# A change to a kernel

A Trainium2 kernel in Tile. Each change is traced through the code before it is run; then its result is given, and at the end why.

## The inputs

From the reference program:

~~~python
D_MODEL = 1024
BATCH = 1
SEQ = 512
DEPTH = 1
D_MIX = D_MODEL
D_LRU = D_MIX // 2
LRU_BLOCKS = 8
LRU_BLOCK = D_LRU // LRU_BLOCKS
CONV_WIDTH = 4
LRU_C = 8.0
N_HEADS = 8
N_KV_HEADS = 2
GQA_GROUP = N_HEADS // N_KV_HEADS
HEAD_DIM = (D_MIX - D_LRU) // N_HEADS
D_ATTN = N_HEADS * HEAD_DIM
WINDOW = 128
BLOCK_Q = 128
D_FF = 2816
RMS_EPS = 1e-6
D_IN = 2 * D_LRU + (N_HEADS + 2 * N_KV_HEADS) * HEAD_DIM
MASK_VALUE = -1e30
kernel_name = "hybrid_rglru_swa_sink_macaron"
_drawn_inputs = setup_inputs
def setup_inputs(seed: int = 0) -> dict:
    key = jax.random.key(seed)
    ks = jax.random.split(key, 32)
    f32 = jnp.float32
    def nrm(k, shape, scale):
        return jax.random.normal(k, shape, f32) * scale
    def gain(k, n):
        return 1.0 + 0.05 * jax.random.normal(k, (DEPTH, n), f32)
    u = jax.random.uniform(ks[13], (DEPTH, D_LRU), f32, 0.9, 0.999)
    return {
        "x": jax.random.normal(ks[0], (BATCH, SEQ, D_MODEL), f32),
        "ffn1_pre_g": gain(ks[1], D_MODEL),
        "ffn1_w_gu": nrm(ks[2], (DEPTH, D_MODEL, 2 * D_FF), D_MODEL ** -0.5),
        "ffn1_w_down": nrm(ks[3], (DEPTH, D_FF, D_MODEL), D_FF ** -0.5),
        "ffn1_post_g": gain(ks[4], D_MODEL),
        "mix_pre_g": gain(ks[5], D_MODEL),
        "w_in": nrm(ks[6], (DEPTH, D_MODEL, D_IN), D_MODEL ** -0.5),
        "conv_w": nrm(ks[7], (DEPTH, CONV_WIDTH, D_LRU), CONV_WIDTH ** -0.5),
        "conv_b": nrm(ks[8], (DEPTH, D_LRU), 0.01),
        "w_rg": nrm(ks[9], (DEPTH, LRU_BLOCKS, LRU_BLOCK, LRU_BLOCK), LRU_BLOCK ** -0.5),
        "b_rg": nrm(ks[10], (DEPTH, D_LRU), 0.01),
        "w_ig": nrm(ks[11], (DEPTH, LRU_BLOCKS, LRU_BLOCK, LRU_BLOCK), LRU_BLOCK ** -0.5),
        "b_ig": nrm(ks[12], (DEPTH, D_LRU), 0.01),
        "lru_lambda": jnp.log(u) - jnp.log1p(-u),
        "sinks": nrm(ks[14], (DEPTH, N_HEADS), 1.0),
        "g_lru_out": gain(ks[15], D_LRU),
        "g_attn_out": gain(ks[16], D_ATTN),
        "w_o": nrm(ks[17], (DEPTH, D_MIX, D_MODEL), D_MIX ** -0.5),
        "mix_post_g": gain(ks[18], D_MODEL),
        "ffn2_pre_g": gain(ks[19], D_MODEL),
        "ffn2_w_gu": nrm(ks[20], (DEPTH, D_MODEL, 2 * D_FF), D_MODEL ** -0.5),
        "ffn2_w_down": nrm(ks[21], (DEPTH, D_FF, D_MODEL), D_FF ** -0.5),
        "ffn2_post_g": gain(ks[22], D_MODEL),
    }
def setup_inputs(seed=0):
    import zlib
    import numpy as np
    out = dict(_drawn_inputs(seed))
    spreads = {}
    factors = {'conv_b': 2.778, 'b_rg': 39.638, 'b_ig': 28.127, 'ffn2_post_g': 3.582}
    for name, (base, spread) in spreads.items():
        noise = np.random.default_rng([zlib.crc32(name.encode()), seed]).standard_normal(out[name].shape)
        drawn = base * np.exp(spread * noise) if base else spread * noise
        out[name] = __import__('jax').numpy.asarray(drawn.astype(out[name].dtype))
    for name, factor in factors.items():
        out[name] = (out[name] * factor).astype(out[name].dtype)
    return out
~~~

## The kernel

This version passes the check below. Parts that the changes do not touch are left out, as marked.

~~~python
from contextlib import ExitStack
import concourse.bass as bass
import concourse.tile as tile
from concourse import mybir
from concourse.masks import make_identity
from concourse._compat import with_exitstack
F32 = mybir.dt.float32
F32R = mybir.dt.float32r
U8 = mybir.dt.uint8
AF = mybir.ActivationFunctionType
ALU = mybir.AluOpType
AX = mybir.AxisListType
P = 128
T = 512
NB = T // P
D = 1024
KD = D // P
F = 2816
FC = F // P
C = 512
KC = C // P
HD = 64
EPS = 1e-6
LRU_C = 8.0
MASK_VALUE = -1e30
NT2K = 38
NW = 8
NWS = 6
NRAW = 5
CLASSIC1, CLASSIC2 = 4, 6
PUMPS = [(2, 1)] * 8 + [(2, 0), (1, 0), (4, 0)]
FILLS = {1: 4, 2: 5, 4: 5, 5: 5, 7: 5}
WARM = 6
AHEAD = 4
LATE = 3
BEFORE = 1
ROWS = [
    ("ffn1_post_g", KD), ("mix_pre_g", KD), ("mix_post_g", KD), ("ffn2_pre_g", KD),
    ("conv_w", 4 * KC), ("conv_b", KC), ("b_rg", KC), ("b_ig", KC), ("lru_lambda", KC),
    ("g_lru_out", KC), ("g_attn_out", KC),
]
class Weights:
    def __init__(self):
        self.raws, self.tiles, self.left, self.units = [], {}, [], []
        self.loaded = self.rounded = self.split = self.taken = 0
        self.ready, self.todo, self.owed = {}, [], []
    def raw(self, load):
        self.raws.append(load)
        self.left.append(0)
        return len(self.raws) - 1
    def unit(self, raw, cast, low, pre=None, first=False):
        self.units.append((raw, cast, low, pre, first))
        self.left[raw] += 1
    def load(self, n=1):
        for _ in range(n):
            self.load_one()
    def load_one(self):
        if self.loaded < len(self.raws):
            self.tiles[self.loaded] = self.raws[self.loaded]()
            self.loaded += 1
    def round(self):
# ... lines 62 to 67 left out
    def fill(self, n, early=False):
        while self.split < min(self.taken + n, len(self.units)):
# ... lines 70 to 77 left out
            if not self.left[raw]:
                if self.owed:
                    self.owed.pop(0)()
                else:
                    self.load()
# ... lines 83 to 97 left out
def tile_layer(ctx: ExitStack, tc: tile.TileContext, out: bass.AP, **ins: bass.AP):
    nc = tc.nc
    pe, dve, act, pool, sync = nc.tensor, nc.vector, nc.scalar, nc.gpsimd, nc.sync
    const = ctx.enter_context(tc.tile_pool(name="const", bufs=1))
    big = ctx.enter_context(tc.tile_pool(name="big", bufs=1))
# ... lines 103 to 109 left out
    ALL = slice(0, T)
    HALF = [slice(0, T // 2), slice(T // 2, T)]
    HALF_D = [slice(0, T), slice(T, D)]
# ... lines 113 to 115 left out
    def t2k(name, dt=F32):
        return big.tile([P, T], dt, tag="t2k", name=name, bufs=NT2K)
# ... lines 118 to 124 left out
        return big.tile([P, T], F32, tag="R", name=name)
# ... lines 126 to 129 left out
    W = Weights()
    w1, w2, w_in, w_o = ins["ffn1_w_gu"], ins["ffn2_w_gu"], ins["w_in"], ins["w_o"]
# ... lines 132 to 144 left out
    class Shared:
        parts = slice(0, KD // 2), slice(KD // 2, KD)
        def tensor_sub(self, lo, x, hi):
            for eng, ks in zip((dve, pool), self.parts):
                eng.tensor_sub(lo[:, ks], x[:, ks], hi[:, ks])
# ... lines 150 to 153 left out
    def add_unit(r, part, nk, c, name, low=dve):
        def two(t, like):
            return t.rearrange("p k (i d) -> p k i d", i=2) if len(like.shape) == 4 else t
        def cast(raw):
            x, (hi, lo) = part(raw), w_tiles(nk, c, name)
            for ks in shared.parts if low is shared else [slice(0, nk)]:
                act.copy(two(hi, x)[:, ks], x[:, ks])
            return hi, lo
        def take_low(raw, hi, lo):
            x = part(raw)
# ... lines 164 to 170 left out
    def add_gate_up(w_gu, f, name):
        g, u = (add_cols(w_gu[:, :, o:o + F], f, KD, f"{name}{s}", 0, (dve, dve) if f else (dve if s == "g" else pool, pool))
                for s, o in (("g", 0), ("u", F)))
# ... lines 174 to 176 left out
    def add_quad(w_gu, f, name):
        half = slice(0, D // 2), slice(D // 2, D)
        srcs = [[w_gu[0, ks, o + f * P:o + (f + 2) * P] for o in (0, F)] for ks in half]
# ... lines 180 to 184 left out
        def unit(block, n, pre=None):
            def cast(raw):
                assert ry < W.loaded
                hi, lo = w_tiles(4, 2 * P, f"{name}{n}{f}_")
                act.copy(hi, of(block))
# ... lines 190 to 202 left out
    def add_octo(w_gu, f, name):
        def srcs(half, q):
            r = half * (D // 2) + q * 2 * P
            return [w_gu[0, r:r + 2 * P, o + f * P:o + (f + 4) * P] for o in (0, F)]
# ... lines 207 to 210 left out
        def unit(block, n, pre=None):
            def cast(raw):
                hi, lo = w_tiles(2, T, f"{name}{n}{f}_")
                act.copy(hi, of(block))
# ... lines 215 to 229 left out
    def add_seven_down(wd, f, name):
        rx, ry = (W.raw(lambda i=i: load_raw([wd[0, (f + k) * P:(f + k + 2) * P, HALF_D[i]] for k in (0, 2)], 2, D, f"{name}{'yx'[i]}d{f}_")) for i in (1, 0))
        first, second = HALF_D
        b11, b21, b12, b22 = (ry, first), (ry, second), (rx, first), (rx, second)
        def of(block):
            return W.tiles[block[0]][:, :, block[1]]
        def unit(block, n, pre=None):
            def cast(raw):
                hi, lo = w_tiles(2, T, f"{name}d{n}{f}_")
                act.copy(hi, of(block))
# ... lines 240 to 255 left out
    for add in add_pair([w1[0, :, o + P:o + 2 * P] for o in (0, F)], KD, "second", (dve, pool)):
        add()
    GROUPS1 = [(0, 4), (4, 8), (8, 12), (12, 16), (16, 22)]
    for g, (f0, f1) in enumerate(GROUPS1):
        if g == 0:
            for f in range(2, f1, 2):
                add_gate_up(w1, f, "a")
# ... lines 263 to 267 left out
        else:
            add_octo(w1, f0, "a")
# ... lines 270 to 273 left out
            add_quad(w1, f0 + 4, "a")
# ... lines 275 to 310 left out
        add_octo(w2, f0, "b")
        add_seven_down(ins["ffn2_w_down"], GROUPS2[g - 1][0] if g > 1 else 2, "b")
    def add_rows(f):
        r = W.raw(lambda: load_raw([ins["ffn2_w_down"][0, f * P:(f + 2) * P, :]], 2, D, f"br{f}"))
        for dh, sl in enumerate(HALF_D):
            def cast(raw, dh=dh, sl=sl):
                hi, lo = w_tiles(2, T, f"br{f}{dh}")
                act.activation(hi, raw[:, :, sl], AF.Copy, scale=-1.0 if dh else 1.0)
                return hi, lo
            def low(raw, hi, lo, dh=dh, sl=sl):
                if dh:
                    dve.scalar_tensor_tensor(lo, raw[:, :, sl], -1.0, hi.bitcast(F32), op0=ALU.mult, op1=ALU.subtract)
                else:
                    dve.tensor_sub(lo, raw[:, :, sl], hi.bitcast(F32))
            W.unit(r, cast, low)
    for f in range(f0, f1, 2):
        add_rows(f)
    def rows_of(name):
        a = ins[name]
        return a[0].rearrange("w (c p) -> (w c) p", p=P) if name == "conv_w" else a[0].rearrange("(c p) -> c p", p=P)
    xn = [[t2k(f"xn{b}{hf}") for hf in range(2)] for b in range(NB)]
    rows_t = t2k("rows")
    g1rows = rows_t[:KD, P:2 * P]
    first_raw = {}
    def load_x(half, hf):
        for b in (2 * half, 2 * half + 1):
            sync.dma_start(xn[b][hf], ins["x"][0, b * P:(b + 1) * P, hf * T:(hf + 1) * T])
    for i in range(2):
        load_x(0, i)
        for o in (0, F):
            r = first_raw[o, i] = t2k(f"first{o}{i}").rearrange("p (k c) -> p k c", k=4)
            sync.dma_start(r, w1[0, i * T:(i + 1) * T, o:o + P].rearrange("(k p) c -> p k c", p=P))
    W.load()
    for i in range(2):
        load_x(1, i)
    n_rows = sum(n for _, n in ROWS)
    rows = rows_t[:n_rows, :P]
    col_of, r0 = {}, 0
    W.load()
    for name, n in ROWS:
        if name in ("b_rg", "b_ig"):
            j = name == "b_ig"
            for i, nm in enumerate(("b_rg", "b_ig")):
                sync.dma_start(rows[r0:r0 + n, SIDE[(i + j) % 2]], rows_of(nm)[:, SIDE[j]])
        else:
            sync.dma_start(rows[r0:r0 + n, :], rows_of(name))
        col_of[name] = (r0, n)
        r0 += n
    sinks = const.tile([P, 8], F32, name="sinks")
    sync.dma_start(sinks, ins["sinks"][0:1, :].to_broadcast([P, 8]))
    ident = const.tile([P, P], F32, name="ident")
    make_identity(nc, ident)
    pool.dma_start(g1rows, rows_of("ffn1_pre_g"))
    def filled(name, w, value):
        t = const.tile([P, w], F32, name=name)
        dve.memset(t, value)
        return t
    ones = const.tile([P, P], F32R, name="ones")
    dve.memset(ones.bitcast(F32), 1.0)
    mean_d = filled("mean_d", 1, 1.0 / D)
    mean_c = filled("mean_c", 1, 1.0 / C)
    eps = filled("eps", 1, EPS)
    eps4 = filled("eps4", 1, 4 * EPS)
    dummy = const.tile([P, 1], F32, name="dummy")
    def preload(func):
        act.activation(dummy, eps, func)
    cols = const.tile([P, n_rows], F32, name="cols")
    half_g = const.tile([P, KD], F32, name="half_g")
    nsink = const.tile([P, 8], F32, name="nsink")
    def colrange(name):
        lo, n = col_of[name]
        return cols[:, lo:lo + n]
    def col(name, i):
        return colrange(name)[:, i:i + 1]
    def make_cols():
        cols_ps = bank("cols_ps")
        pe.transpose(cols_ps[:, :n_rows], rows, ident[:n_rows, :n_rows])
        dve.tensor_copy(cols, cols_ps[:, :n_rows])
        dve.tensor_scalar(half_g, colrange("ffn1_post_g"), 0.5, None, op0=ALU.mult)
        dve.tensor_scalar(nsink, sinks, -1.0, None, op0=ALU.mult)
    def mm3(ps, w, k, x, start, stop):
        (hi, lo), (xh, xl) = w, x
        pe.matmul(ps, hi[:, k, :], xh, start=start, stop=False)
        pe.matmul(ps, hi[:, k, :], xl, start=False, stop=False)
        pe.matmul(ps, lo[:, k, :], xh, start=False, stop=stop)
    def product(w, xs, sl=ALL, name="", hooks=()):
        ps = bank(name)
        hooks = dict(hooks)
        for k, x in enumerate(xs):
            if k in hooks:
                hooks[k]()
            mm3(ps[:, sl], w, k, [t[:, sl] for t in x], k == 0, k == len(xs) - 1)
        return ps
    def k_high(ws, banks, xs, sl, ks, goes_on=False):
        for k in ks:
            xh = xs[k][0][:, sl]
            for (hi, lo), ps in zip(ws, banks):
                pe.matmul(ps[:, sl], hi[:, k, :], xh, start=k == 0 and not goes_on, stop=False, skip_group_check=True)
                pe.matmul(ps[:, sl], lo[:, k, :], xh, start=False, stop=False, skip_group_check=True)
    def k_low(ws, banks, xs, sl, by_k=False):
        n = len(xs)
        each = [(w, k) for k in range(n) for w in zip(ws, banks)] if by_k else [(w, k) for w in zip(ws, banks) for k in range(n)]
        for ((hi, _), ps), k in each:
            pe.matmul(ps[:, sl], hi[:, k, :], xs[k][1][:, sl], start=False, stop=k == n - 1, skip_group_check=True)
    def square(src, sl, name, scale=1.0):
        sq = wt(f"sq_{name}")[:, sl]
# ... lines 417 to 419 left out
    class InvRms:
        def __init__(self, accs, mean, half, name, eps=eps):
            self.accs, self.mean, self.half, self.name, self.eps = accs, mean, half, name, eps
        def stats(self):
            self.ps = ps = bank(f"rms_{self.name}")
            self.dg = []
            for i in range(2):
                b = 2 * self.half + i
                for j, a in enumerate(self.accs):
                    pe.matmul(ps[:, i:i + 1], a[:, b * P:(b + 1) * P], self.mean, start=j == 0, stop=j == len(self.accs) - 1)
            self.invert(ps[:, :2])
        def invert(self, ms, scale=1.0):
# ... lines 432 to 437 left out
            factors, w = [rs], ones.bitcast(F32)
            if split:
# ... lines 440 to 443 left out
                factors, w = [rs, low], ones
            t = wt(f"dg_{n}", T, F32R if split else F32)
            for sl, r in zip(HALF, factors):
                dve.tensor_tensor(t[:, sl].rearrange("p (a b) -> p a b", a=2), ident.unsqueeze(1).to_broadcast([P, 2, P]),
                                  r.unsqueeze(2).to_broadcast([P, 2, P]), op=ALU.mult)
                self.dg.append((w, t[:, sl]))
        def spread(self):
            o = self.ps[:, T // 2:]
            for i, (w, d) in enumerate(self.dg):
                pe.matmul(o, w, d, start=i == 0, stop=i == len(self.dg) - 1)
            return o
    class InvRmsRows:
        def __init__(self, acc, mean, name):
            self.acc, self.mean, self.name = acc, mean, name
        def stats(self):
            self.ps = ps = bank(f"rms_{self.name}")
            for b in range(NB):
                pe.matmul(ps[:, b:b + 1], self.acc[:, b * P:(b + 1) * P], self.mean, start=True, stop=True)
            self.invert(ps[:, :NB])
        def invert(self, ms, scale=1.0):
# ... lines 464 to 471 left out
            for d, r in zip(self.dg, (rs, low)):
                dve.tensor_tensor(v4(d), ident.unsqueeze(1).to_broadcast([P, NB, P]), r.unsqueeze(2).to_broadcast([P, NB, P]), op=ALU.mult)
        def spread(self):
            for i, d in enumerate(self.dg):
                pe.matmul(self.ps, ones, d, start=i == 0, stop=i == 1)
            return self.ps
    def stream():
        xs = [wpool.tile([P, 4 * T], F32, tag="raw", name=f"xT{i}", bufs=NRAW) for i in range(2)]
        return xs, [x[:, c * T:(c + 1) * T] for x in xs for c in range(4)]
    x_tiles, xT = stream()
    xT_hbm = [hbm.tile([P, 4 * T], F32, name=f"xT_hbm{i}") for i in range(2)]
    def x_parts(name):
        return [(t2k(f"xh_{name}{c}", F32R), t2k(f"xl_{name}{c}", F32R)) for c in range(KD)]
    def x_high(x, src, gain, sl):
        act.activation(x[0][:, sl], src, AF.Copy, scale=gain)
    def x_low(x, src, gain, sl):
        dve.scalar_tensor_tensor(x[1][:, sl], src, gain, x[0].bitcast(F32)[:, sl], op0=ALU.mult, op1=ALU.subtract)
# ... lines 489 to 495 left out
    class Next:
# ... lines 497 to 504 left out
        def high(self, c, h):
            x_high(self.xs[c], xT[c][:, HALF[h]], col(self.pre, c), HALF[h])
        def low(self, c, sl):
            x_low(self.xs[c], xT[c][:, sl], col(self.pre, c), sl)
        def sum_squares(self):
            for c in range(KD):
                if c == 0:
                    act.activation(self.acc, xT[c], AF.Square)
                else:
                    dve.tensor_add(self.acc, self.acc, square(xT[c], ALL, f"n{self.name}{c}"))
        def stats(self):
            self.rms.stats()
        def spread(self):
            if self.R is None:
                self.R = big.tile([P, T], F32, tag="R", name=f"R_{self.name}")
                act.copy(self.R, self.rms.spread())
        def sums(self, k):
            n = f"{self.name}{k}"
            xa, xb, t13, t24 = (wt(f"{s}_{n}") for s in ("xa", "xb", "ta", "tb"))
            b11 = t2k(f"b11_{n}", F32R)
            highs = [t2k(f"{s}h_{n}", F32R) for s in ("b2", "t13", "t24")]
            for x, c in ((xa, k), (xb, k + 4)):
                dve.scalar_tensor_tensor(x, xT[c], self.gain(c), self.R, op0=ALU.mult, op1=ALU.mult)
            (al, ar), (bl, br), (t1, t3), (t2, t4) = (sides(x) for x in (xa, xb, t13, t24))
            act.copy(in_turn(b11[:, HALF[0]]), dealt(xa, slice(0, 1)))
            dve.tensor_sub(t1, ar, al)
            dve.tensor_sub(t3, br, ar)
            dve.tensor_sub(t2, br, t1)
            dve.tensor_sub(t4, bl, t2)
            for h, x in zip(highs, (xb, t13, t24)):
                act.copy(in_turn(h), dealt(x))
            self.made = n, xa, b11, highs, (xb, t13, t24)
        def lows(self, k):
            n, xa, b11, highs, xs = self.made
            l, r = HALF
            dve.tensor_sub(in_turn(b11[:, r]), dealt(xa, slice(0, 1)), in_turn(b11.bitcast(F32)[:, l]))
            self.t["b11", k] = b11[:, l], b11[:, r]
            for s, h, x, names in zip(("b2", "t13", "t24"), highs, xs, (("b21", "b22"), ("t1", "t3"), ("t2", "t4"))):
                lo = t2k(f"{s}l_{n}", F32R)
                dve.tensor_sub(in_turn(lo), dealt(x), in_turn(h.bitcast(F32)))
                for i, m in enumerate(names):
                    self.t[m, k] = h[:, HALF[i]], lo[:, HALF[i]]
    class Residual:
# ... lines 548 to 552 left out
        def chunk(self, c, ps, part=None, eng=pool, first=None):
            if part is not None:
                (dve.tensor_sub if c >= KD // 2 else dve.tensor_add)(part, ps, part)
            else:
                part = t2k(f"y_{self.name}{c}")
                dve.tensor_copy(part, ps)
            self.ys[c] = part
            self.two = self.two or eng is not pool
            acc = self.acc if eng is pool else self.acc2
            if (c == 0) if first is None else first:
                act.activation(acc, part, AF.Square)
            else:
                eng.tensor_add(acc, acc, square(part, ALL, f"{self.name}{c}"))
        def late(self, c, ps, part, h):
            sl = HALF[h]
            if part is not None:
                self.ys[c] = part
                (dve.tensor_sub if c >= KD // 2 else dve.tensor_add)(part[:, sl], ps[:, sl], part[:, sl])
            else:
                if self.ys[c] is None:
                    self.ys[c] = t2k(f"y_{self.name}{c}")
                dve.tensor_copy(self.ys[c][:, sl], ps[:, sl])
        def late_square(self, c, h):
            self.sq = square(self.ys[c][:, HALF[h]], HALF[h], f"{self.name}{c}{h}")
        def late_add(self, h, first):
            sl = HALF[h]
            if first and not self.two:
                dve.tensor_add(self.acc2[:, sl], self.acc[:, sl], self.sq)
                return
            if first:
                dve.tensor_add(self.acc2[:, sl], self.acc2[:, sl], self.acc[:, sl])
            dve.tensor_add(self.acc2[:, sl], self.acc2[:, sl], self.sq)
        def scale(self, c, h, bc):
            y = self.ys[c][:, HALF[h]]
            dve.scalar_tensor_tensor(y, y, self.gain(c), bc, op0=ALU.mult, op1=ALU.mult)
        def add(self, c, h):
            sl = HALF[h]
            (pool if c % 2 else dve).tensor_add(xT[c][:, sl], self.ys[c][:, sl], xT[c][:, sl])
    def boundary(res, late, xs, parts, nxt, name):
        for i, (c, w) in enumerate(late):
            b = product(w, xs, HALF[0], f"{name}y{c}0")
# ... lines 594 to 597 left out
        def steps(ks, h, bc):
            for k in ks:
                res.scale(k, h, bc)
            for k in ks:
                res.add(k, h)
            for k in ks:
                nxt.high(k, h)
        bcs = [None, None]
        def spread(h):
            bcs[h] = res.rms[h].spread()
        def spread_a():
            spread(0)
            steps((0, 1), 0, bcs[0])
        n = len(xs)
        hooks = [{}, {n // 2: res.rms[0].stats, n // 2 + 1: lambda: W.fill(4)}, {0: spread_a}]
        for i, (c, w) in enumerate(late):
            b = product(w, xs, HALF[1], f"{name}y{c}1", hooks[i])
# ... lines 615 to 634 left out
        ws = [W.take(0) for _ in range(4)]
        banks = [bank(f"{name}n{i}") for i in range(4)]
        k_high(ws, banks, nxt.xs, HALF[0], range(0, 4))
# ... lines 638 to 641 left out
        res.rms[1].stats()
        for k in (6, 7):
            nxt.high(k, 0)
        for k in range(BEFORE):
            nxt.low(k, HALF[0])
        k_high(ws, banks, nxt.xs, HALF[0], range(4, 6))
        spread(1)
# ... lines 649 to 654 left out
        k_high(ws, banks, nxt.xs, HALF[0], range(6, 8))
        for k in range(KD):
            nxt.low(k, HALF[1] if k < BEFORE else ALL)
        W.fill(2)
        nxt.sum_squares()
        k_high(ws, banks, nxt.xs, HALF[1], range(8), True)
        k_low(ws, banks, nxt.xs, ALL, True)
# ... lines 662 to 668 left out
    class Hidden:
# ... lines 670 to 672 left out
        def gate(self, f, pg):
            gs = self.g[f] = wt(f"gs{self.name}{f}")
            dve.tensor_mul(gs, pg, self.nxt.R)
            act.activation(gs, gs, AF.Silu)
# ... lines 677 to 681 left out
        def split(self, f):
            us, n = self.u.pop(f), f"{self.name}{f}"
            hh, hl = (spare.pop(), spare.pop()) if spare else (t2k(f"hh{n}", F32R), t2k(f"hl{n}", F32R))
            if self.in_blocks:
                act.copy(in_turn(hh), dealt(us))
                dve.tensor_sub(in_turn(hl), dealt(us), in_turn(hh.bitcast(F32)))
            else:
                act.copy(hh, us)
                dve.tensor_sub(hl, us, hh.bitcast(F32))
            self.hs[f] = (hh, hl)
        def high(self, name, x):
            hh = t2k(f"hh{name}", F32R)
            act.copy(*by_blocks(hh, x))
            self.forms[name] = hh, x
        def low(self, name):
            hh, x = self.forms[name]
            hl = t2k(f"hl{name}", F32R)
# ... lines 699 to 725 left out
        def quad(self, f, last, ahead, beside=lambda i: None):
            n = f"{self.name}{f}"
            l, r = HALF
            hs = [(t2k(f"hh{n}{j}", F32R), t2k(f"hl{n}{j}", F32R)) for j in range(2)]
            def seven(b, form, first, ahead=AHEAD):
                hi, lo = W.take(ahead)
                for j in range(2):
                    o, js = b[:, HALF[j]], slice(j * P, (j + 1) * P)
                    for k in range(4):
                        xh, xl = self.nxt.t[form, k]
                        for i, (w, x) in enumerate(((hi, xh), (hi, xl), (lo, xh))):
                            pe.matmul(o, w[:, k, js], x, start=first and i + j + k == 0, stop=k == 3 and i == 2, skip_group_check=True)
            def low_parts(x, h):
                def own(t):
                    return dealt(t, slice(h, h + 1))
                for j in range(2):
                    act.copy(own(hs[j][0]), in_turn(x[:, HALF[j]]))
                for j in range(2):
                    hh, hl = hs[j]
                    dve.tensor_sub(own(hl), in_turn(x[:, HALF[j]]), own(hh.bitcast(F32)))
# ... lines 746 to 751 left out
            act.copy(B, A)
            beside(0)
            seven(D, "t3", True)
            act.copy(p7, D)
            beside(1)
            seven(A, "t2", False)
            act.copy(u2, A)
            beside(2)
            seven(B, "b21", False)
            W.later(1, act.activation, p1, B, AF.Silu)
            beside(3)
            seven(A, "t1", False)
            act.copy(u4, A)
# ... lines 765 to 772 left out
            act.activation(g1, A, AF.Silu)
# ... lines 774 to 782 left out
        def octo(self, f, beside, soon=False):
# ... lines 784 to 788 left out
            def seven(b, form, first, i):
                for q in range(2):
                    hi, lo = W.take(3 if soon and i == 6 and q else AHEAD)
                    for tb in range(2):
                        blk = slice(tb * P, (tb + 1) * P)
                        for k in range(2):
                            xh, xl = self.nxt.t[form, 2 * q + k]
                            for j, (x, w) in enumerate(((xh, hi), (xl, hi), (xh, lo))):
                                pe.matmul(b[tb], x[:, blk], w[:, k, :], start=first and q + k + j == 0, stop=q + k == 2 and j == 2, skip_group_check=True)
# ... lines 798 to 816 left out
            silu = lambda o, x: act.activation(o, x, AF.Silu)
# ... lines 818 to 820 left out
            each(act.copy, B, A)
            seven(Dd, "t3", True, 1)
            each(act.copy, p7, Dd)
            seven(A, "t2", False, 2)
            each(act.copy, u2, A)
# ... lines 826 to 828 left out
            each(act.copy, u4, A)
# ... lines 830 to 843 left out
        def seven_forms_of(self, f, h_hbm, at=(1, 2.5, 3.5, 4.5, 5.5, 6), dealt_halves=False):
            x = {}
            def fetch():
                if h_hbm is None:
                    z = self.all_held.rearrange("p (s j t) -> p s j t", s=2, j=2)
                    for i in range(2):
                        for h in range(2):
                            x[i, h] = z[:, i, :, HALF[h]]
# ... lines 852 to 859 left out
                for s in range(2):
                    for h in range(2):
                        x[s, h] = z[:, (2 * s + h) * T:(2 * s + h + 1) * T]
                        sync.dma_start(x[s, h].rearrange("p (j n) -> p j n", j=2), h_hbm[2 * s * P:2 * (s + 1) * P, HALF[h]].rearrange("(j p) n -> p j n", p=P))
# ... lines 864 to 866 left out
            first, second = ([lambda: self.seven_right(f, x[0, 1], 0)], [lambda: self.seven_left(f, x[1, 0], 1)]), [lambda: self.seven_right(f, x[1, 1], 1)]
            step = [lambda: self.steps.pop(0)()]
            return dict(zip(at, ([fetch], [begin], first[0], first[1], second, step, step)))
        def fetched(self, f, h_hbm, new=t2k):
# ... lines 871 to 874 left out
        def classic(self, n, banks, extra, ahead=AHEAD, held={}):
# ... lines 876 to 885 left out
            for f in range(2, n):
                pg = product(W.take(ahead, bool(held)), xs, name=f"pg{self.name}{f}", hooks={4: nxt.stats} if f == 2 and nxt.R is None else {})
                if f == 2:
                    nxt.spread()
# ... lines 890 to 915 left out
    def seven_down(hid, f, one, part, forms, ahead, beside={}, keep=False, hold=False):
# ... lines 917 to 920 left out
        for n, (banks, form, blocks) in enumerate(((A, "a11", []), (Dd, "s3", [(1, 1)]), (B, "a12", [(0, 0)]), (A, "s2", [(1, 0)]),
# ... lines 922 to 926 left out
            if form == "a11":
                for i in range(2):
                    act.copy(B[i], A[i])
            if hid.steps and form != "s3":
                hid.steps.pop(0)()
            for i in range(2 if form in (("s3", "s2") if keep else ("a12", "s3", "s2", "s4") + (() if hold else ("a22", "s1"))) else 0):
                if keep:
                    o = part(*blocks[0], i)
                    dve.tensor_add(o, o, banks[i])
                    continue
                st = (wt if form == "s1" else free.pop() if free else t2k)("stage")
                act.copy(st, banks[i])
                for half, dh in blocks:
                    o = part(half, dh, i)
# ... lines 941 to 944 left out
    n1 = Next("a", gain=lambda c: g1[:, c:c + 1])
    ssx = const.tile([P, 2 * NB], F32, name="ssx")
    g1 = const.tile([P, KD], F32, name="g1")
    def turn_early():
        tp = [bank(f"xtp{c}0") for c in (0, 2)]
        for i in range(2):
            for cc in range(4):
                j = cc % 2
                pe.transpose(tp[cc // 2][:, (2 * j + i) * P:(2 * j + i + 1) * P], xn[i][0][:, cc * P:(cc + 1) * P], ident)
        return dict(zip((0, 2), tp))
    def turn(h, c):
        tp = bank(f"xtp{c}{h}")
        for j in range(2):
            for i in range(2):
                cc = c + j
                pe.transpose(tp[:, (2 * j + i) * P:(2 * j + i + 1) * P], xn[2 * h + i][cc // 4][:, (cc % 4) * P:(cc % 4 + 1) * P], ident)
        return tp
    def turned_high(h, c, tp, eng=act):
        for j in range(2):
            x, g = n1.xs[c + j], g1[:, c + j:c + j + 1]
            if eng is act:
                x_high(x, tp[:, HALF[j]], g, HALF[h])
            else:
                dve.tensor_scalar(x[0][:, HALF[h]], tp[:, HALF[j]], g, None, op0=ALU.mult)
    def turned_low(h, c, tp):
        for j in range(2):
            x_low(n1.xs[c + j], tp[:, HALF[j]], g1[:, c + j:c + j + 1], HALF[h])
    def turned_copy(h, c, tp):
        for j in range(2):
            dve.tensor_copy(xT[c + j][:, HALF[h]], tp[:, HALF[j]])
    ws = [w_tiles(KD, P, f"first{i}") for i in range(2)]
    def piece(j, i):
        (hi, lo), sl = ws[j], slice(4 * i, 4 * i + 4)
        return hi[:, sl, :], lo[:, sl, :], first_raw[(0, F)[j], i]
    def first_hi(j, i):
        hi, lo, raw = piece(j, i)
        act.copy(hi, raw)
    def first_lo(j, i, eng=dve):
        hi, lo, raw = piece(j, i)
        eng.tensor_sub(lo, raw, hi.bitcast(F32))
    class InvRmsX(InvRmsRows):
        def early(self):
            ss = small.tile([P, NB], F32, tag="ss", name=f"ss_{self.name}", bufs=1)
            sx = ssx.rearrange("p (b h) -> p b h", h=2)
            dve.tensor_add(ss, sx[:, :, 0], sx[:, :, 1])
            self.invert(ss, 1.0 / D)
        def stats(self):
            self.ps = bank(f"rms_{self.name}")
    n1.rms = InvRmsX(None, None, "x")
    warm = bank("warm")
    def spin(n):
        for i in range(n):
            pe.matmul(warm[:, (i % 4) * P:(i % 4 + 1) * P], ident, ident, start=True, stop=True)
    spin(WARM)
    g1_ps = bank("g1_ps")
    tps = turn_early()
    pe.transpose(g1_ps[:, :KD], g1rows, ident[:KD, :KD])
    dve.tensor_copy(g1, g1_ps[:, :KD])
    spin(6)
    banks = [bank(f"a_first{i}") for i in range(4)]
    def passes(js, ks, part=0, xpart=0, stop=False):
        for j in js:
            for k in ks:
                pe.matmul(banks[j][:, HALF[0]], ws[j][part][:, k, :], n1.xs[k][xpart][:, HALF[0]],
                          start=k == 0 and part == xpart, stop=stop and k == KD - 1)
    first_hi(0, 0)
    turned_high(0, 0, tps[0])
    turned_high(0, 2, tps[2])
    first_lo(0, 0)
    first_hi(1, 0)
    turned_low(0, 0, tps[0])
    turned_low(0, 2, tps[2])
    first_lo(1, 0)
    lower, upper = range(4), range(4, KD)
    passes((0,), lower)
    tps |= {c: turn(0, c) for c in (4, 6)}
    passes((0,), lower, 1)
    first_hi(0, 1)
    turned_high(0, 4, tps[4])
    first_hi(1, 1)
    turned_high(0, 6, tps[6], dve)
    first_lo(0, 1)
    first_lo(1, 1, pool)
    for c in (4, 6):
        turned_low(0, c, tps[c])
    passes((1,), lower)
    passes((0, 1), lower, 0, 1)
    passes((1,), lower, 1)
    passes((0, 1), upper)
    passes((0, 1), upper, 1)
    passes((0, 1), upper, 0, 1, True)
    ws += [W.take(0) for _ in range(2)]
    for c in range(0, KD, 2):
        turned_copy(0, c, tps[c])
    passes((2, 3), range(KD))
    passes((2, 3), range(KD), 1)
    passes((2, 3), range(KD), 0, 1, True)
    for b in range(NB):
        for hf in range(2):
            act.activation(wt(f"xsq{b}{hf}"), xn[b][hf], AF.Square, accum_out=ssx[:, 2 * b + hf:2 * b + hf + 1])
    n1.rms.early()
    tps = {c: turn(1, c) for c in range(0, KD, 2)}
    for c in range(0, KD, 2):
        turned_high(1, c, tps[c])
    for c in range(0, KD, 2):
        turned_low(1, c, tps[c])
    for c in range(0, KD, 2):
        turned_copy(1, c, tps[c])
    W.fill(2)
    k_high(ws, banks, n1.xs, HALF[1], range(6))
    n1.stats()
    n1.spread()
    preload(AF.Silu)
    n1.sums(0)
    k_high(ws, banks, n1.xs, HALF[1], range(6, 8))
    k_low(ws, banks, n1.xs, HALF[1])
    n1.lows(0)
    n1.sums(1)
    n1.lows(1)
    make_cols()
    def decay_factor():
        lam = colrange("lru_lambda")
        def s4(name):
            return const.tile([P, KC], F32, name=name)
        nabs = s4("nabs")
        dve.tensor_scalar(nabs, lam, -1.0, None, op0=ALU.mult)
        dve.tensor_tensor(nabs, nabs, lam, op=ALU.min)
        z = s4("z")
        act.activation(z, nabs, AF.Exp)
        s = s4("s")
        dve.tensor_scalar(s, z, 2.0, None, op0=ALU.add)
        dve.reciprocal(s, s)
        dve.tensor_mul(s, s, z)
        s2 = s4("s2")
        dve.tensor_mul(s2, s, s)
        q = s4("q")
        dve.tensor_scalar(q, s2, 1.0 / 15, None, op0=ALU.mult)
        for n in (13, 11, 9, 7, 5, 3):
            dve.scalar_tensor_tensor(q, q, 1.0 / n, s2, op0=ALU.add, op1=ALU.mult)
        dve.scalar_tensor_tensor(q, q, 1.0, s, op0=ALU.add, op1=ALU.mult)
        ka = s4("ka")
        dve.tensor_scalar(ka, lam, 0.0, LRU_C, op0=ALU.min, op1=ALU.mult)
        dve.scalar_tensor_tensor(ka, q, -2.0 * LRU_C, ka, op0=ALU.mult, op1=ALU.add)
        nka = s4("nka")
# ... lines 1089 to 1091 left out
    up8 = t2k("up8", U8).rearrange("p (a b) -> p a b", a=NB)
    up8f = up8.rearrange("p a b -> p (a b)")
    def load_gates():
        t = t2k("gates_raw").rearrange("p (a b) -> p a b", a=KC)
# ... lines 1096 to 1100 left out
    def split_gates():
        tiles = fours("gates", F32R)
        for nm, w in gw.items():
            hi, lo = (tiles.pop().rearrange("p (a b) -> p a b", a=KC) for _ in range(2))
            act.copy(hi, w)
# ... lines 1106 to 1117 left out
    hid = Hidden("a", n1)
# ... lines 1119 to 1122 left out
    def by_dealt_tokens(banks, w, h, first):
        for i in range(2):
            for k in range(2):
                by_token_blocks(banks[i], h, w, k, slice((2 * i + k) * P, (2 * i + k + 1) * P), first and k == 0, k == 1)
# ... lines 1127 to 1154 left out
    def first_down(hs):
        for dh in range(2):
            ybanks = [bank(f"ya0{dh}{tb}") for tb in range(NB)]
            for f in range(len(hs)):
# ... lines 1159 to 1162 left out
                if (dh, f) in ((0, 1), (0, 2), (0, 3), (1, 0)):
                    n = 4 * dh + f
                    (n1.sums if n in (1, 3) else n1.lows)(2 if n < 3 else 3)
                    if n == 3:
                        lend(x_tiles)
                        W.load(2)
            for tb in range(NB):
                st = t2k("stage")
# ... lines 1171 to 1175 left out
    def give_back():
        tiles, xT[:] = stream()
# ... lines 1178 to 1182 left out
    for g, (f0, f1) in enumerate(GROUPS1):
        if g:
# ... lines 1185 to 1188 left out
            if f1 == FC:
                held[0, 1] = held[1, 1]
                W.owed = [W.load, W.load, lambda: read_rows(1), lambda: None]
# ... lines 1192 to 1203 left out
        for c in range(KD):
            if c == 0:
                load_gates()
            if c == 1:
                move_sums(1)
                preload(AF.Sqrt)
# ... lines 1210 to 1226 left out
        return product(W.take(ahead), mx.xs, name=name, hooks=hooks)
# ... lines 1228 to 1236 left out
    def conv(c0, xps):
        for j in range(2):
            ci = c0 + j
            xcs.append(t2k(f"xc{ci}"))
# ... lines 1241 to 1245 left out
    def lru_gates(ci):
        banks = bank(f"rg{ci}"), bank(f"ig{ci}")
# ... lines 1248 to 1251 left out
        r, other, ig = t2k(f"r{ci}"), wt(f"other{ci}"), wt(f"ig{ci}")
        act.activation(r, banks[0], AF.Sigmoid, bias=col("b_rg", ci))
        sync.dma_start(ig[SIDE[0], :], r[SIDE[1], :])
        act.activation(other, banks[1], AF.Sigmoid, bias=col("b_ig", ci))
# ... lines 1256 to 1259 left out
        t = t2k(f"th{ci}")
# ... lines 1261 to 1264 left out
    def split_xc(ci):
        xh, xl = wt(f"xch{ci}", T, F32R), wt(f"xcl{ci}", T, F32R)
        act.copy(xh, xcs[ci])
        pool.tensor_sub(xl, xcs[ci], xh.bitcast(F32))
        xc_parts[ci] = xh, xl
    pk = in_product("pk", {4: mx.stats}, 2)
    W.fill(3)
    mx.spread()
# ... lines 1273 to 1277 left out
    def in_parts(b, first, name, low=dve):
        dve.tensor_mul(first, b[:, :P], R[:, :P])
# ... lines 1280 to 1283 left out
        else:
            xh, xl = t2k(f"{name}h", F32R), t2k(f"{name}l", F32R)
        act.copy(xh, x)
# ... lines 1287 to 1295 left out
    for j in range(4):
# ... lines 1297 to 1301 left out
        if j == 0:
            vt = bank("vt")
            for b in range(NB):
                pe.transpose(vt[:, b * P:(b + 1) * P], vT[:, b * P:(b + 1) * P], ident)
            v = home[0][:, P + 2 * T:P + 2 * T + 8 * (HD + 1)]
            dve.tensor_copy(v.rearrange("p (h d) -> p h d", d=HD + 1)[:, :, :HD], vt.rearrange("p (h d) -> p h d", d=HD))
    preload(AF.Exp)
# ... lines 1309 to 1317 left out
    def turned_gate(ci, b):
        Gs[ci] = scaled(t2k(f"G{ci}"), b)
# ... lines 1320 to 1354 left out
    ssq = const.tile([P, NB], F32, name="ssq")
# ... lines 1356 to 1411 left out
    def turn_p(b, n):
        p = unit[b, n]
        pt = bank(f"pt{b}{n}")
        for j in range(4):
            hs = slice(j * P, (j + 1) * P)
            pe.transpose(pt[:, hs], p[:, hs], ident)
        pa = wt(f"pa{b}{n}")
        act.copy(pa, pt)
# ... lines 1420 to 1425 left out
    def values(b, n):
# ... lines 1427 to 1440 left out
        if n == 0:
            unit[b, "yn"] = home[0][:, P + b * T:P + (b + 1) * T] if b < 2 else t2k(f"yn{b}")
        yn = unit[b, "yn"]
        dve.tensor_mul(yn[:, HALF[n]].rearrange("p (h d) -> p h d", h=4), heads[:, :, :HD], rden.unsqueeze(2).to_broadcast([P, 4, HD]))
# ... lines 1445 to 1452 left out
    rat = const.tile([P, NB], F32, name="rat")
# ... lines 1454 to 1467 left out
    for now in range(n_units + 2):
# ... lines 1469 to 1490 left out
        if now == 5:
            for ci in range(KC):
                root(ci)
            preload(AF.Exp)
# ... lines 1495 to 1500 left out
        if now == n_units:
            preload(AF.Sqrt)
            root_rms(slice(0, NB - 1))
    root_rms(slice(NB - 1, NB))
    preload(AF.Gelu_apprx_tanh)
# ... lines 1506 to 1514 left out
    tps = [bank(f"atp{ci}") for ci in range(KC)]
    def turn_rows(b, ci):
        pe.transpose(tps[ci][:, b * P:(b + 1) * P], yns[b][:, ci * P:(ci + 1) * P], ident)
# ... lines 1518 to 1520 left out
    for ci, tp in enumerate(tps):
        turn_rows(NB - 1, ci)
        ysp[ci + KC] = (spare.pop(), spare.pop()) if spare else (t2k(f"yah{ci}", F32R), t2k(f"yal{ci}", F32R))
        x_high(ysp[ci + KC], tp, col("g_attn_out", ci), ALL)
# ... lines 1525 to 1530 left out
    def low_rows(ci):
        x_low(ysp[ci + KC], tps[ci], col("g_attn_out", ci), ALL)
# ... lines 1533 to 1541 left out
    def add_square(ci):
        if ci == 0:
            act.activation(accl, hl[0], AF.Square)
        else:
            dve.tensor_add(accl, accl, square(hl[ci], ALL, f"l{ci}"))
# ... lines 1547 to 1549 left out
    preload(AF.Sqrt)
# ... lines 1551 to 1553 left out
    def wo_attn(cs, between=lambda: None):
        ks = range(KC, KD)
        for k in ks:
            for c in cs:
                for part in ws[c]:
                    pe.matmul(banks[c], part[:, k, :], ysp[k][0], start=k == KC and part is ws[c][0], stop=False)
            if k == KC:
                between()
        for c in cs:
            for k in ks:
                pe.matmul(banks[c], ws[c][0][:, k, :], ysp[k][1], start=False, stop=False)
    def spread_lru():
        bc = lrms.spread()
        for ci in range(KC):
            dve.tensor_mul(hl[ci], hl[ci], bc)
            y = t2k(f"ylh{ci}", F32R), t2k(f"yll{ci}", F32R)
            x_high(y, hl[ci], col("g_lru_out", ci), ALL)
            x_low(y, hl[ci], col("g_lru_out", ci), ALL)
            ysp[ci] = y
    ws, banks = [], []
    for c in range(EARLY):
        ws.append(W.take(0))
# ... lines 1576 to 1581 left out
        elif c == EARLY - 2:
            wo_attn([c], lrms.stats)
# ... lines 1584 to 1586 left out
    for k in (0, 1):
        for c in range(EARLY):
            mm3(banks[c], ws[c], k, ysp[k], False, False)
    for c in range(EARLY):
        for k in (2, 3):
            mm3(banks[c], ws[c], k, ysp[k], False, k == 3)
# ... lines 1593 to 1597 left out
    banks = boundary(res, late, ysp, None, n2, "m")
# ... lines 1599 to 1606 left out
    def turn_back(c):
        z = t2k(f"z{c}")
        dve.transpose(z, xT[c])
# ... lines 1610 to 1613 left out
    def by_tokens(banks, w, h, first):
        (hi, lo), (hh, hl_) = w, h
        for i in range(2):
            for k in range(2):
                js = slice(k * (T // 2) + i * P, k * (T // 2) + (i + 1) * P)
                pe.matmul(banks[i], hh[:, js], hi[:, k, :], start=first and k == 0, stop=False, skip_group_check=True)
                pe.matmul(banks[i], hh[:, js], lo[:, k, :], start=False, stop=False, skip_group_check=True)
                pe.matmul(banks[i], hl_[:, js], hi[:, k, :], start=False, stop=k == 1, skip_group_check=True)
    def classic_down(hs, f0, f1, others=lambda dh, f: None, **kw):
        for dh in range(2):
            ybanks = [bank(f"yb{f0}{dh}{tb}") for tb in range(NB)]
            for f in range(f0, f1):
                if f % 2 == 0:
                    w = W.take(2)
                for tb in range(NB):
                    mm3_out(ybanks[tb], hs[f - f0], tb, w, f % 2, ALL, f == f0, f == f1 - 1)
                others(dh, f)
            for tb in range(NB):
                st = t2k("stage")
# ... lines 1633 to 1636 left out
    def read(half, dh):
        for tb in (2 * half, 2 * half + 1):
            in_hbm[tb, dh] = parts[tb, dh]
            parts[tb, dh] = t2k(f"yp{tb}{dh}")
# ... lines 1641 to 1648 left out
    def read_gain():
        for dh in range(2):
            grow.append(t2k(f"grow{dh}"))
# ... lines 1652 to 1655 left out
    for g, (f0, f1) in enumerate(GROUPS2):
# ... lines 1657 to 1663 left out
        held = {f: hid.all_held[:, (f - 2) * T:(f - 1) * T] for f in range(2, f1)}
        h_hbm[2] = None
        turns = [(turn_back, c) for c in range(KD)]
        hs = hid.classic(f1, banks, {1: turns[:5], 2: [(n2.sums, 0)] + turns[5:7], 2.5: [(n2.lows, 0)], 3.5: [(n2.sums, 1)], 4: [(n2.lows, 1)] + turns[7:], 4.5: [(n2.sums, 2)], 5: [(n2.lows, 2)], 5.5: [(n2.sums, 3)]}, AHEAD - 1, held)
        def others(dh, f):
            for fn, k in {(0, 0): [(n2.lows, 3)]}.get((dh, f), ()):
                fn(k)
            if (dh, f) == (0, 0):
                W.load(2)
        classic_down(hs, f0, 2, others)
        before = 2
# ... lines 1675 to 1678 left out
    preload(AF.Sqrt)
# ... lines 1680 to 1687 left out
    for y, ps in ((parts[0, 1], kept[1, 1][0]), (parts[1, 1], kept[1, 1][1]), (parts[NB - 1, 1][:, HALF[1]], kept[1, 1][1][:, HALF[1]])):
# ... lines 1689 to 1732 left out
_INS = [
    "x", "ffn1_pre_g", "ffn1_w_gu", "ffn1_w_down", "ffn1_post_g", "mix_pre_g", "w_in", "conv_w", "conv_b",
# ... lines 1735 to 1754 left out
~~~

## The check

Each version is built for the chip and then run in the instruction-level simulator with its race detector on. The run must end, and the outputs must be finite and agree with the reference within bounds. A version can fail by a data race, a semaphore race, a deadlock, NaN or inf, wrong values, a read of memory that it has not written, or a refusal by the build. The simulator fills memory that was never written with NaN and refuses most reads of bytes that still belong to an earlier tile. Tile gives a tile its slot at its first write; tiles of one tag take their slots in the order in which the code first writes them, while other ready work may be reordered; a deadlock over slots is found when the kernel is built.

## Change 1, to the kernel above

~~~diff
--- before.py
+++ after.py
@@ -23,7 +23,7 @@
 EPS = 1e-6
 LRU_C = 8.0
 MASK_VALUE = -1e30
-NT2K = 38
+NT2K = 34
 NW = 8
 NWS = 6
 NRAW = 5
~~~

### Trace

1. The diff has one hunk: `NT2K = 38` becomes `NT2K = 34`. The constant is read in `big.tile([P, T], dt, tag="t2k", name=name, bufs=NT2K)`. The SBUF tag `t2k` loses four slots of 512 × 4 = 2048 bytes per partition, so 76 KiB becomes 68 KiB. No shape, index, PSUM bank, operand or instruction changes.

2. Could space be refused? The pool shrinks by 8 KiB per partition, so the build has more room than before. No printed assert reads `NT2K`. A space refusal closes on the constant itself.

3. Could a smaller ring expose stale data? A tile gets its slot at its first write, after the former owner is released, and the waits follow from tracked accesses. Fewer slots lengthen waits; they do not remove one. What remains is whether the tiles that must be live together still fit.

4. Startup count. `xn` is 4 × 2 = 8, `rows_t` is 1 and `first_raw` is 4, giving 13. `x_parts` supplies 8 pairs, 16 tiles if n1 uses it, for 29. The weight and residual streams use the tag `raw`. 29 is below 34, so this part fits.

5. Sums count. One `sums(k)` makes `b11` and three `highs`, which is 4 `t2k` tiles. One `lows(k)` makes three `lo` tiles. That is 7 per k, and all are stored in `self.t` for `seven(...)`, which reads `self.nxt.t[form, k]` in every later group. Four values of k give 28 tiles held through the grouped part of the FFN. With 38 slots, 10 remain for everything else; with 34, 6 remain.

6. FFN1, first down. `hs` holds `CLASSIC1` = 4 hidden pairs, up to 8 tiles where `spare` is empty. At (0,1) `sums(2)` gives 14 + 4 + 8 = 26; at (0,2) `lows(2)` gives 29; at (0,3) `sums(3)` gives 33. A `stage` tile makes 34. At (1,0) `lows(3)` asks for three more: 28 + 8 = 36. That fits 38 and exceeds 34. Is that a cycle by itself? The dh = 1 matmuls can read `hs[0]` and release it without those lows, so this place alone may only stall.

7. FFN2, classic part. The calls include `n2.sums` 0 at 2, lows 0 at 2.5, sums 1 at 3.5, lows 1 at 4, sums 2 at 4.5, lows 2 at 5. At 4.5 the 16 parts in `nxt.xs` are still wanted by the f = 5 product. With k = 0 and 1 there are 14 more, hidden pairs 0 and 1 add up to 4 where `spare` is empty, and `sums(2)` adds 4: at most 16 + 14 + 4 + 4 = 38. This is exactly the old count. With 34 slots and that full count, the four sums tiles would wait for an `xs` tile to be released, after the f = 5 matmuls.

8. Does that wait turn into a circle? `sums(2)` first writes `xa`, `xb`, `t13`, `t24` as `wt` tiles, then its `t2k` highs. While the highs have no slot, those work tiles stay held. Later `gate` calls also take `wt(f"gs...")`, in code order behind them, and gates drain the PSUM banks that products need. If `wt` runs short, products wait for gates, gates for sums, sums for the products' release of `xs`. The `wt` depth and the body of `classic` are left out, so this is possible rather than proved.

9. Grouped part. `high` and `low` each take a `t2k` tile per down form, and `seven_forms_of` schedules them at 2.5 to 6 while all 28 tiles are still held. With 6 slots left, three pairs fill the pool; with 10, five pairs. Printed `at` entries schedule `begin`, two first forms, a second and two steps before the down runs, and `seven_down` also takes `stage`. Here the 28 are needed again by the next group, so their release cannot rescue a blocked form. `free` may relieve it, in lines left out.

10. Boundary "m": `ysp` up to 16, `ys` 8 and the first two highs make 26. This is below 34 on the printed count.

11. Weighing: values, races and NaN have no route, since only slot waits change. Printed counts reach 36 and up to 38 against 34 slots, and the grouped part keeps 28 pinned while forms queue behind them. A circular slot wait found at the build is the expected failure; the left-out bodies leave room for mere stalling.

Verdict before the run: it deadlocks (chance of passing: 22 in 100).

### Result

The version deadlocked.

~~~text
DeadlockException: Deadlock detected!
Tile hhs2_1568 (needed by I-1569, InstTensorCopy from kernel.py::694) is waiting for a slot of tag 't2k' of pool 'big' (bufs=34); all of that tag's slots are held by b11_a0_487, b11_a1_560, b11_a2_808, b11_a3_862, b2h_a0_488, b2h_a1_561, b2h_a2_809, b2h_a3_863, b2l_a0_550, b2l_a1_575, b2l_a2_840, b2l_a3_918, hha12_1509, hha22_1564, hhs1_1566, hhs3_1464, hla12_1511, hls3_1466, t13h_a0_489, t13h_a1_562, t13h_a2_810, t13h_a3_864, t13l_a0_552, t13l_a1_577, t13l_a2_842, t13l_a3_920, t24h_a0_490, t24h_a1_563, t24h_a2_811, t24h_a3_865, t24l_a0_554, t24l_a1_579, t24l_a2_844, t24l_a3_922.
If the tiles on a line above must be live at the same time, raise bufs= for their tag or give some of them another tag.
  line 1751, in kernel: with _tile.TileContext(nc) as tc:
~~~

## Why change 1 failed

Another version passed the same check. Against the failing version (the hunks that bear on the fault; 4 others are left out):

~~~diff
--- before.py
+++ after.py
@@ -23,14 +23,14 @@
 EPS = 1e-6
 LRU_C = 8.0
 MASK_VALUE = -1e30
-NT2K = 34
+NT2K = 38
 NW = 8
 NWS = 6
 NRAW = 5
 CLASSIC1, CLASSIC2 = 4, 6
 PUMPS = [(2, 1)] * 8 + [(2, 0), (1, 0), (4, 0)]
 FILLS = {1: 4, 2: 5, 4: 5, 5: 5, 7: 5}
-WARM = 6
+WARM = 7
 AHEAD = 4
 LATE = 3
 BEFORE = 1
~~~

The cause is `NT2K = 34`, read as `bufs=NT2K` by `t2k`. The message lists 34 holders. Each of the four values of k holds seven operand tiles: `b11`, `b2h`, `b2l`, `t13h`, `t13l`, `t24h` and `t24l`, which makes 28. `sums` and `lows` keep them in `self.t`, and `seven` reads them again in every group after the classic one.

The other six belong to the down forms: the pairs `hha12`/`hla12` and `hhs3`/`hls3`, and the highs `hha22` and `hhs1`, whose lows hold no slot yet. The next first write is `hhs2_1568`, wanted by I-1569, likely the `act.copy(*by_blocks(hh, x))` in `high`. No slot is left. The 28 are still owed to later gate/up products, and the form tiles to `seven_down`, whose order starts "a11", "s3", "a12", "s2". That the uses which would free a form tile are ordered behind this copy is likely; the message names the holders, not the closing edge, and those bodies are partly left out.

The rule, that a tile takes a slot at its first write and the build stops when none can come free, comes from the stated check and the message. Hunk 1 restores `NT2K = 38`, so ten slots stand beside the 28 instead of six. That is a cure: tiles that must live together have room.

On a chip. The build stops while the instructions are being ordered, so no program exists and nothing reaches a chip.

The trace in hindsight. The forecast was right. Step 9 decided it, on step 5's 28 pinned tiles: six slots were left and down forms queued for them; the message shows 28 + 6. Its "three pairs fill the pool" gives the right total, though the real six were two pairs and two lone highs. Its "two steps" is wrong for the printed default: `at` has six entries against a list of seven, and `zip` drops the last, so one step is scheduled; the calls themselves are not printed.

Step 7's "This is exactly the old count" is false as a full count: the sum leaves out the `turn_back` tiles `t2k(f"z{c}")`, all eight issued by hook 4, whose release is not printed. Step 8's circle through `wt` rested on left-out lines and stays open, as does any shortage in FFN2; the build stopped in FFN1. Step 6's doubt is settled: the build got past `lows(3)`, since `b2l_a3` and its fellows hold slots.

To carry over. When `bufs` of a shared tag is cut, subtract the tiles that every later group still reads, then compare the rest with the most tiles of the next stage that must be live at the same time.
